# A change to a kernel

A Trainium2 kernel in Tile for eight cores. Each change is traced through the code before it is run; then its result is given, and at the end why.

## The inputs

From the reference program:

~~~python
D_MODEL = 1024
BATCH = 1
SEQ = 512
DEPTH = 1
POOL_WINDOWS = (2, 4, 8, 16)
N_POOL_GROUPS = 4
POOL_WIDTH = D_MODEL // 2
POOL_GROUP = POOL_WIDTH // N_POOL_GROUPS
POOL_OUT_GROUP = D_MODEL // N_POOL_GROUPS
DN_HEADS = 8
DN_HEAD_DIM = 128
DN_WIDTH = DN_HEADS * DN_HEAD_DIM
CONV_K = 4
CHUNK = 64
D_FF = 4 * D_MODEL
PLE_DIM = 256
LN_EPS = 1e-5
RMS_EPS = 1e-6
L2_EPS = 1e-6
DEEPNORM_ALPHA = (2.0 * DEPTH) ** 0.25
DEEPNORM_BETA = (8.0 * DEPTH) ** -0.25
QKV_WIDTH = 3 * DN_WIDTH
IN_WIDTH = POOL_WIDTH + QKV_WIDTH + DN_WIDTH + DN_HEADS + DN_HEADS + 2 * D_MODEL
SPLIT_POINTS = (
    POOL_WIDTH,
    POOL_WIDTH + QKV_WIDTH,
    POOL_WIDTH + QKV_WIDTH + DN_WIDTH,
    POOL_WIDTH + QKV_WIDTH + DN_WIDTH + DN_HEADS,
    POOL_WIDTH + QKV_WIDTH + DN_WIDTH + 2 * DN_HEADS,
    POOL_WIDTH + QKV_WIDTH + DN_WIDTH + 2 * DN_HEADS + D_MODEL,
)
kernel_name = "hybrid_pool_gdn_deepnorm_ple"
_first_inputs = setup_float32
_narrow_inputs = setup_float32
~~~

The reference program's inputs, by name, type and shape, before any split over the cores:

~~~text
x: bfloat16 [1, 512, 1024]
p: bfloat16 [1, 1, 512, 256]
ln_in_g: bfloat16 [1024]
ln_in_b: bfloat16 [1024]
w_in: bfloat16 [1, 1024, 6672]
pool_w: bfloat16 [1, 4, 128, 256]
pool_scale: bfloat16 [1, 1024]
conv_w: bfloat16 [1, 4, 3072]
a_log: bfloat16 [1, 8]
dt_bias: bfloat16 [1, 8]
o_norm_w: bfloat16 [1, 128]
w_out: bfloat16 [1, 1024, 1024]
ln1_g: bfloat16 [1, 1024]
ln1_b: bfloat16 [1, 1024]
w_up: bfloat16 [1, 1024, 4096]
w_down: bfloat16 [1, 4096, 1024]
ple_gate_w: bfloat16 [1, 1024, 1024]
ple_proj_w: bfloat16 [1, 256, 1024]
ln2_g: bfloat16 [1, 1024]
ln2_b: bfloat16 [1, 1024]
~~~

## The kernel

This version passes the check below. Parts that the changes do not touch are left out, as marked.

~~~python
import numpy as np
import ml_dtypes
from concourse import mybir
import concourse.bass as bass
from concourse.libnrt import PhysicalAddress, get_dma_mask_from_physical, logical_to_physical_core_id
BF = mybir.dt.bfloat16
F32 = mybir.dt.float32
I32 = mybir.dt.int32
AF = mybir.ActivationFunctionType
OP = mybir.AluOpType
ALPHA = 2.0 ** 0.25
GROUPS = [list(range(8))]
# ... lines 13 to 23 left out
def _tables():
# ... lines 25 to 28 left out
    ident = (j == f).astype(np.float32)
    neg = np.where(f < j, -1e30, 0.0)
    masks = []
    for b in LEVELS:
        same = (j // (2 * b)) == (f // (2 * b))
        masks.append(np.where(same & (j % (2 * b) < b) & (f % (2 * b) >= b), -1.0, 0.0))
    hi = np.float32(np.asarray(ALPHA, np.float32).astype(bf))
    lo = np.float32(ALPHA) - hi
    cb = np.concatenate([ident, neg] + masks + [ident * hi, ident * lo], axis=1).astype(bf)
# ... lines 38 to 42 left out
    for w in (2, 4, 8, 16):
        d = f - j
        first = np.where((d >= 0) & (d < w), 1.0 / np.minimum(f + 1, w), 0.0) - ident
        rest = np.where((d >= 0) & (d < w), 1.0 / w, 0.0) - ident
        d2 = f + 128 - j
        prev = np.where((d2 >= 0) & (d2 < w), 1.0 / w, 0.0)
        band.append(np.concatenate([first, rest, prev], axis=1))
    band = np.stack(band).astype(bf)
    return cb, ft, band
class Plan:
# ... lines 53 to 55 left out
    def add(self, eng, dur, fn, deps=(), pr=5, grp=None, at=0.0):
        self.ops.append((eng, dur, fn, tuple(d for d in deps if d is not None), pr, grp, at))
        return len(self.ops) - 1
    def order(self):
# ... lines 60 to 62 left out
        for o in self.ops:
            if o[5] is not None:
                left[o[5]] = left.get(o[5], 0) + 1
        alloc, released, seq = [], {}, []
        todo = set(range(n))
        while todo:
            cand = []
            for i in todo:
                eng, dur, fn, deps, pr, grp, at = self.ops[i]
                if any(end[d] is None for d in deps):
                    continue
                t = max(free.get(eng, 0.0), at)
# ... lines 75 to 81 left out
                cand.append((t, pr - 0.6 if grp in alloc else pr, i))
# ... lines 83 to 94 left out
            eng, dur, fn, deps, pr, grp, at = self.ops[i]
            end[i] = t + dur
            free[eng] = t + dur
            if grp is not None:
                if grp not in alloc:
                    alloc.append(grp)
# ... lines 101 to 103 left out
            seq.append((t, len(seq), i))
# ... lines 105 to 111 left out
def kernel(tc, ins, outs):
    nc = tc.nc
    V, A, T, G, S = nc.vector, nc.scalar, nc.tensor, nc.gpsimd, nc.sync
# ... lines 115 to 128 left out
    def act(out, in_, func, **kw):
# ... lines 130 to 132 left out
        state["ops"].append(ins)
        return ins
    LNEXP, EXPTANH = "natural_log_exp_and_others", "exp_and_others"
    with tc.sbuf_pool(name="sb", bufs=1) as sb, tc.sbuf_pool(name="wk", bufs=2) as wk, \
# ... lines 137 to 155 left out
        def m2t(ph, shape=(128, 512), dt=F32):
            return pm.tile(list(shape), dt, name=f"m2{ph}", tag=f"m2{ph}")
# ... lines 158 to 164 left out
        def bfr(lo, shape):
            n = int(np.prod(shape[1:]))
            return shaped(bfs[:].rearrange("p a b -> p (a b)")[:, lo:lo + n], shape)
# ... lines 168 to 173 left out
        A.dma_start(out=cb[:, 0:128], in_=cb_d[:, 0:128])
        prA = sb.tile([16, 128], BF, name="prA")
        A.dma_start(out=prA[0:8, :], in_=ins["ln_in_g"].rearrange("(k p) -> k p", p=128))
        A.dma_start(out=prA[8:16, :], in_=ins["ln_in_b"].rearrange("(k p) -> k p", p=128))
# ... lines 178 to 198 left out
        A.dma_start(out=cb[:, 128:1408], in_=cb_d[:, 128:1408])
# ... lines 200 to 210 left out
        for ph in range(2):
# ... lines 212 to 214 left out
        wdn = sb.tile([128, 16, 1024], BF, name="wdn")
        wple = sb.tile([128, 2, 1024], BF, name="wple")
        def stream(dst, src):
# ... lines 218 to 220 left out
            last.append(ins_)
# ... lines 222 to 230 left out
        for k in range(16):
            stream(wdn[:, k, :], rows("w_down")[:, k, :])
        ident = cb[:, 0:128]
        neg = cb[:, 128:256]
        aI = [cb[:, 1152:1280], cb[:, 1280:1408]]
# ... lines 236 to 251 left out
        tpa = bfr(0, [128, 16])
# ... lines 253 to 272 left out
        def rsqrt(dst, x, n, v, nm, e):
            y = wk.tile([128, n], F32, name="y" + nm)
            w = wk.tile([128, n], F32, name="w" + nm)
# ... lines 276 to 295 left out
        P = Plan(3)
# ... lines 297 to 304 left out
        def pst(ph):
            if ph not in ps:
                ps[ph] = [m2t(i, (128, 4, 256), BF) for i in range(2)]
# ... lines 308 to 316 left out
        def plan_stats(t, at):
            a = None
            for h in range(2):
                a = P.add("V", 0.6, lambda h=h: V.bn_stats(sts[t][:, 6 * h:6 * h + 6], xs[t][:, 512 * h:512 * h + 512]), [a], t, at=at)
            return P.add("V", 0.08, lambda: V.bn_aggr(mv[:, t, :], sts[t][:]), [a], t)
        def plan_turn(t, rd, pr, deps=()):
# ... lines 323 to 326 left out
            def n1():
                for k in (0, 4, 1, 5, 2, 6, 3, 7):
                    T.transpose(pst(t // 2)[k // 4][:, k % 4, (t % 2) * 128:(t % 2) * 128 + 128], xn[t][:, k * 128:(k + 1) * 128], ident)
# ... lines 330 to 339 left out
        def keep():
            T.matmul(zbank[:, 256:512], wm[:, 0:128], wm[:, 0:256], start=True, stop=True)
        a0, a1 = plan_stats(0, 11.4), plan_stats(1, 12.2)
        su0 = P.add("A", 1.04, lambda: A.activation(junk[:], xs[2], AF.Identity, accum_out=su_[:, 0:1]), [], 2, at=13.0)
        ra = P.add("A", 0.43, lambda: rstd(0, 2), [a0, a1], 0)
        su1 = P.add("A", 1.04, lambda: A.activation(junk[:], xs[2], AF.Square, accum_out=su_[:, 1:2]), [su0, ra], 2)
        na = P.add("A", 0.1, lambda: act(negA[:, 0:1], ad[:, 0:1], AF.Exp), [su1], 3, at=15.0)
# ... lines 347 to 351 left out
        tg = P.add("P", 0.05, lambda: T.transpose(tpa[:], prA[:], ident[0:16, 0:16]), [], 0, at=15.2)
        gt = P.add("V", 0.08, lambda: V.tensor_copy(gbT[:], tpa[:]), [tg], 0)
        fr = {}
        def tb():
            fr["tpb"] = bfr(16, [128, 14])
            T.transpose(fr["tpb"][:], prB[:], ident[0:14, 0:14])
        tb_ = P.add("P", 0.05, tb, [gt], 1, at=17.9)
        pt_ = P.add("V", 0.08, lambda: V.tensor_copy(prT[:], fr["tpb"][:]), [tb_], 1)
        def dgk():
            for n in range(4, 8):
                V.tensor_scalar(dg[:, n, :], ident, prT[:, n:n + 1], None, OP.mult)
# ... lines 363 to 379 left out
        for i, k in enumerate((0, 4, 1, 5, 2, 6, 3, 7)):
            a = P.add("P", mm(256), lambda i=i, k=k: kproj(k, i == 0, i == 7), [a, ev[k]], 1, "kap", at=16.6)
        a = P.add("A", 0.27, lambda: A.copy(raws[1][:, 3:259], bt["kap"][:]), [a], 0, "kap")
# ... lines 383 to 393 left out
        ka = P.add("V", 0.34, lambda: V.scalar_tensor_tensor(kT[:, 0:256], fr["ke"][:], 2.0, bt["kac"][:], OP.mult, OP.mult), [kl], 0, "kac")
        for i in range(70):
            P.add("P", mm(256), keep, [], 99, at=9.1 + 0.13 * i)
        def dgq():
            for n in (0, 1, 2, 3, 8, 9, 10, 11):
                G.tensor_scalar(dg[:, n, :], ident, prT[:, n:n + 1], None, OP.mult)
# ... lines 400 to 406 left out
        def rates2(ph):
            c2 = slice(2 * ph, 2 * ph + 2)
# ... lines 409 to 411 left out
        def plan_rates(ph, deps, pr, lds=None):
# ... lines 413 to 432 left out
        def plan_decay(ph, ld, pr):
            c2 = slice(2 * ph, 2 * ph + 2)
            t = {}
            def d0():
                t["gU"] = wk.tile([128, 2, 128], F32, name="gU", tag="fa")
                for c in range(2):
                    V.tensor_scalar(t["gU"][:, c, :], ut, g[:, 2 * ph + c:2 * ph + c + 1], None, OP.mult)
            a = P.add("V", 0.4, d0, [ld], pr)
# ... lines 441 to 446 left out
            def d2():
                V.tensor_scalar(ngc[:, c2], t["gcp"][:, 0, :], -1.0, None, OP.mult)
                V.tensor_copy(kin[:, 1:4, c2], t["gcp"][:])
                t["gbm"] = wk.tile([128, 2, 128], F32, name="gbm", tag="fb")
                V.tensor_tensor(t["gbm"][:], bt[f"gb{ph}"][:].rearrange("p (c f) -> p c f", c=2), neg.unsqueeze(1).to_broadcast([128, 2, 128]), OP.add)
            c_ = P.add("V", 0.5, d2, [b], pr, f"gb{ph}")
# ... lines 453 to 457 left out
            e = P.add("A", 0.75, d3, [c_], pr)
            eb_.append(P.add("A", 0.27, lambda: act(ebc[:, ph * 256:ph * 256 + 256], bt[f"gb{ph}"][:], AF.Exp), [b, c_], pr + 2, f"gb{ph}"))
            return e
        tanhs = []
        def half_proj(acc, w, lo, n_, pr, grp, at):
            def pj(h, ks):
                for k in ks:
                    T.matmul(acc()[:, h - lo:h - lo + 256], w[:, k, :], hT[:, k, h:h + 256], start=(k == 0), stop=(k == 7))
            a = None
            for h in range(lo, lo + n_, 256):
                for q in range(2):
                    a = P.add("P", 4 * mm(256), lambda h=h, q=q: pj(h, range(4 * q, 4 * q + 4)), [a] + list((ew if h else ev).values()), pr, grp, at=at)
            return a
        def plan_conv(w, n, dst, lo, n_, pr, nm, deps=(), ld=None, at=0.0, dd_=None):
            cs = slice(lo, lo + n_)
            a = None
            gp, gc = (None, None) if nm == "k" else (nm + "p", nm + "c")
            def bank(x):
                if nm != "k":
                    return tile_of(nm + x, (128, n_))
                if "k" not in bt:
                    bt["k"] = m2t(1, (128, 2, 256))
                return bt["k"][:, "pc".index(x), :]
            a = half_proj(lambda: bank("p"), w, lo, n_, pr, gp, at)
            raw = raws[n]
            a = P.add("A", 0.48 if n_ == 512 else 0.27, lambda: A.copy(raw[:, 3 + lo:3 + lo + n_], bank("p")[:]), [a], pr, gp)
            def cv(js):
                acc = bank("c")
                for j in js:
# ... lines 487 to 494 left out
            tanhs.append(a)
            return P.add("V", 0.6 if n_ == 512 else 0.34, lambda: V.scalar_tensor_tensor(dst[:, cs], t["th"][:], 1.0, bank("c")[:], OP.add, OP.mult), [a], pr, gc)
        idb = ident.unsqueeze(1).to_broadcast([128, 2, 128])
        dms = {}
        def plan_keys(ph, kd, ed, pr):
            cs = slice(ph * 256, ph * 256 + 256)
            c2 = slice(2 * ph, 2 * ph + 2)
            t = {}
            def s0():
                t["sq"] = wk.tile([128, 256], BF, name="sqk")
                V.tensor_tensor(t["sq"][:], kT[:, cs], kT[:, cs], OP.mult)
            a = P.add("V", 0.2, s0, [kd], pr)
            def s1():
                t["KK"] = [sml([128, 128]) for _ in range(2)]
                for c in range(2):
                    sl = slice((2 * ph + c) * 128, (2 * ph + c + 1) * 128)
                    T.matmul(t["KK"][c], kT[:, sl], kT[:, sl], start=True, stop=True)
# ... lines 512 to 535 left out
            def s5():
                inv[ph] = m2t(ph, (128, 2, 2, 128))
                for c in range(2):
                    T.matmul(inv[ph][:, 0, c, :], D[:, 0, 2 * ph + c, :], ident, start=True, stop=True)
            a = P.add("P", 2 * mm(128), s5, [a], pr)
            def s6():
                y0 = wk.tile([128, 2, 2, 128], BF, name=f"yz{ph}")
# ... lines 543 to 546 left out
        def plan_level(ph, n, y, z, pr):
# ... lines 548 to 552 left out
            a = P.add("P", 2 * mm(128), l0, [y, dms.get((ph, n))], pr)
            def l1():
                t["P"] = wk.tile([128, 2, 128], BF, name=f"P{ph}")
                V.tensor_tensor(t["P"][:], inv[ph][:, 0, :, :], idb, OP.add)
# ... lines 557 to 564 left out
            def l3():
                yz[ph] = wk.tile([128, 2, 2, 128], BF, name=f"yz{ph}")
                if n < 6:
                    A.copy(yz[ph][:, 1, :, :], inv[ph][:, 1, :, :])
            y = P.add("A", 0.27 if n < 6 else 0.0, l3, [a], pr)
            def l4():
                if n % 2 != ph:
                    A.copy(yz[ph][:, 0, :, :], zt[ph])
# ... lines 573 to 584 left out
        def plan_expand(ph, deps, pr):
            t = {}
            def e0():
                t["tk"] = bfr(512 + 256 * ph, [128, 2, 128])
                for c in range(2):
                    T.transpose(t["tk"][:, c, :], kT[:, (2 * ph + c) * 128:(2 * ph + c + 1) * 128], ident)
# ... lines 591 to 599 left out
        def plan_queries(deps, ld, pr):
            a = plan_conv(w_q, 0, qT, 0, 512, pr, "q", ew.values(), ld, 20.0, dq)
            t = {}
            def q0():
                for c in range(4):
                    sl = slice(c * 128, (c + 1) * 128)
                    T.matmul(tile_of("QK", (128, 4, 128))[:, c, :], kT[:, sl], qT[:, sl], start=True, stop=True)
# ... lines 607 to 610 left out
            c_ = P.add("A", 0.53, q1, [a] + eb_, pr)
# ... lines 612 to 614 left out
            r.append(P.add("G", 1.1, lambda: G.tensor_tensor(qg[:], qT[:], ebc[:], OP.mult), [a] + eb_, pr))
# ... lines 616 to 619 left out
            d = P.add("P", 0.08, q3, [c_], pr)
            return r + [P.add("V", 0.07, lambda: V.tensor_scalar(eq[:], t["qs"], 1.28e-4, 5.12e-10, OP.mult, OP.add), [d], pr)]
# ... lines 622 to 624 left out
        def plan_gates(c, ld, pr):
            nm = f"g{c}"
            t, a = {}, None
            def g0(ks):
                acc = tile_of(nm, (128, 384))
                for k in ks:
                    T.matmul(acc[:], hT[:, k, c * 128:(c + 1) * 128], w_t[:, k, :, :].rearrange("p a f -> p (a f)"), start=(k == 0), stop=(k == 7))
            for q in range(4):
                a = P.add("P", 2 * mm(384), lambda q=q: g0((2 * q, 2 * q + 1)), [a] + list(ev.values() if c < 2 else list(ew.values()) + tanhs), pr if c < 2 else 2.5, nm, at=25.9)
            def g1():
                t["th"] = wk.tile([128, 256], BF, name="gth")
                act(t["th"][:], bt[nm][:, 0:256], AF.Tanh, scale=0.5)
# ... lines 637 to 639 left out
            def e2():
                t["th"] = wk.tile([128, 256], BF, name="gth")
                act(t["th"][:], t["e"][:], AF.Exp, scale=-1.0)
            u = P.add("A", 0.16, lambda: A.copy(uu[:, c, :], bt[nm][:, 256:384]), [a], pr, nm)
            if c < 2:
                b = P.add("A", 0.27, g1, [a, u, ld], pr, nm)
                tanhs.append(b)
# ... lines 647 to 650 left out
            def g2():
                zs = wk.tile([128, 128], BF, name="zs")
                s_, o_ = (1.0, OP.add) if c < 2 else (2.0, OP.mult)
                V.scalar_tensor_tensor(zs[:], t["th"][:, 0:128], s_, bt[nm][:, 0:128], o_, OP.mult)
                V.scalar_tensor_tensor(Gt[:, c, :], t["th"][:, 128:256], s_, zs[:], o_, OP.mult)
            return u, P.add("V", 0.41, g2, [b, u], pr, nm)
        def plan_ga(ld, pr):
# ... lines 658 to 662 left out
            tanhs.append(b)
# ... lines 664 to 666 left out
        def plan_pooled(ph, us, gad, pr, free):
# ... lines 668 to 670 left out
            def p0():
                dp = zlow
                for c in (2 * ph, 2 * ph + 1):
                    sl = slice(c * 128 - lo, c * 128 + 128 - lo)
                    T.matmul(dp[:, sl], uu[:, c, :], band[:, 0:128] if c == 0 else band[:, 128:256], start=True, stop=(c == 0))
                    if c:
                        T.matmul(dp[:, sl], uu[:, c - 1, :], band[:, 256:384], start=False, stop=True)
            a = P.add("P", 4 * mm(128), p0, us + [free], pr)
            def p1():
                t["dd"] = wk.tile([128, 256], BF, name="dd")
                A.copy(t["dd"][:], zlow)
            a = dds[ph] = P.add("A", 0.27, p1, [a], pr)
            c_ = P.add("P", mm(256), lambda: T.matmul(zlow, pw[:], t["dd"][:], start=True, stop=True), [a], pr)
            return P.add("V", 0.34, lambda: V.tensor_tensor(YA[:, lo:lo + 256], zlow, tas["ta"][:, lo:lo + 256], OP.mult), [c_, gad], pr)
        Vn = sb.tile([128, 4, 128], BF, name="Vn")
        rt = sb.tile([128, 4], F32, name="rt")
        def plan_norms(ph, d):
            c2 = slice(2 * ph, 2 * ph + 2)
# ... lines 689 to 698 left out
        def plan_values(rds, ld, pr):
            a = plan_conv(w_v, 2, vT, 0, 512, pr, "v", ew.values(), ld, 21.5, dq)
            t = {}
            def v0():
                t["tv"] = bfr(0, [128, 4, 128])
                for c in range(4):
                    T.transpose(t["tv"][:, c, :], vT[:, c * 128:(c + 1) * 128], ident)
# ... lines 706 to 710 left out
        def pool_work():
# ... lines 712 to 718 left out
            for i in range(2):
                fin.append(sb.tile([128, 8, 256], BF, name=f"fin{i}", tag=f"xf{i}"))
# ... lines 721 to 727 left out
        def embed():
            ppT = sb.tile([128, 2, 64], BF, name="ppT")
            tpp = sml([128, 2, 64], BF)
            for k in range(2):
                T.transpose(tpp[:, k, :], pp_[:, k * 128:(k + 1) * 128], ident[0:64, 0:64])
            V.tensor_copy(ppT[:], tpp[:])
            for ph in range(2):
                plp = big((128, 256))
                for k in range(2):
                    for q in range(4):
                        T.matmul(plp[32 * q:32 * q + 32, :], ppT[:, k, 32 * ph:32 * ph + 32], wple[:, k, 256 * q:256 * q + 256], start=(k == 0), stop=(k == 1), tile_position=(0, 32 * q))
# ... lines 739 to 746 left out
        def plan_chunk(c, y0d, wd, sd, dep, ln, pr):
            spd = sps.get(c - 1)
            ph, cl = c // 2, c % 2
            sl = slice(c * 128, (c + 1) * 128)
# ... lines 751 to 775 left out
            def c3():
                if c:
                    T.matmul(ot, qg[:, sl], St()[:], start=True, stop=False)
                T.matmul(ot, AT[:, c, :], t["y"][:], start=(c == 0), stop=True)
            a = P.add("P", 0.14, c3, [sd, yd, wd] + dep[0], pr + 1)
            def c4():
                so_ = wk.tile([128, 128], BF, name="so")
# ... lines 783 to 787 left out
            def c5():
                t["og"] = wk.tile([128, 128], BF, name="og")
                V.scalar_tensor_tensor(t["og"][:], ot, t["sm"][:, 1:2], Gt[:, c, :], OP.mult, OP.mult)
            a = P.add("V", 0.26, c5, [a, dep[1][c]], pr + 1)
            def c6():
                t["tr"] = (zbank if ph == 0 else smls)[:, 256 * (1 - ph):256 * (1 - ph) + 64].bitcast(BF) if cl else bfr(512 + 128 * c, [128, 128])
                marks["tr", c] = T.transpose(t["tr"], t["og"][:], ident)
            a = P.add("P", 0.08, c6, [a], pr + 1)
            m0 = mix[ph][:, 4 * cl:4 * cl + 4, :, :]
            def c7():
                V.scalar_tensor_tensor(m0[:, :, 0, :], t["tr"].rearrange("p (a f) -> p a f", a=4), hq[:], YA[:, sl].rearrange("p (a f) -> p a f", a=4), OP.mult, OP.add)
# ... lines 799 to 808 left out
        def plan_scan(ph, zd, sd, dep, kd_, vd, ln, pr):
# ... lines 810 to 822 left out
            for c in cs:
                sd, m = plan_chunk(c, [zd] + vd, wd, sd, dep, ln, pr)
                ms.append(m)
# ... lines 826 to 828 left out
        r0a, _, r0 = plan_rates(0, ev.values(), 1)
# ... lines 830 to 834 left out
        e1_ = plan_decay(1, r1, 3)
        y1, s1 = plan_keys(1, kd, e1_, 3)
        za = zb = None
        for n in range(1, 7):
            y0, za = plan_level(0, n, y0, za, 1)
            y1, zb = plan_level(1, n, y1, zb, 2)
        nd1 = plan_norms(1, s1)
        xds = plan_expand(0, [s0], 4.2), plan_expand(1, [s1], 5)
        qd = plan_queries([s0, s1, kd, ka], ld, 5)
        vd = plan_values([nd0, nd1], ld, 4)
        h1T = [None, None]
        def plan_norm(src, deps, J, n, gb, dst, tag, pr, ln=None, sums=None):
            t = {}
            w = n / 512
            def a0():
                st = wk.tile([128, 6], F32, name=f"st{tag}")
                t["mv"] = wk.tile([128, 2], F32, name=f"mv{tag}")
                V.bn_stats(st[:], src())
                V.bn_aggr(t["mv"][:], st[:])
                V.scalar_tensor_tensor(t["mv"][:, 1:2], t["mv"][:, 0:1], t["mv"][:, 0:1], t["mv"][:, 1:2], OP.mult, OP.add)
            a = P.add("V", 0.6 * w + 0.5, a0, deps, pr) if sums is None else deps[0]
            def a1():
                t["mp"] = sml([128, 2])
                T.matmul(t["mp"], J, (sums() if sums else t["mv"])[:], start=True, stop=True)
            a = P.add("P", 0.12, a1, [a], pr)
            def a2():
                t["mu"] = wk.tile([128, 2], F32, name=f"mu{tag}")
                V.tensor_copy(t["mu"][:], t["mp"])
                t["nv"] = wk.tile([128, 2], F32, name=f"nv{tag}")
                V.scalar_tensor_tensor(t["nv"][:, 0:1], t["mu"][:, 0:1], t["mu"][:, 0:1], t["mu"][:, 1:2], OP.mult, OP.subtract)
            a = P.add("V", 0.33, a2, [a], pr)
            def a3():
                act(t["nv"][:, 1:2], t["nv"][:, 0:1], AF.Ln, scale=-1.0, bias=eps5[:])
                act(t["nv"][:, 1:2], t["nv"][:, 1:2], AF.Exp, scale=-0.5)
            b = P.add("A", 0.45, a3, [a, ln], pr)
            def a4():
                t["t"] = wk.tile([128, n], F32, name=f"t{tag}", tag="fb" if n == 256 else "t1")
                V.scalar_tensor_tensor(t["t"][:], src(), t["mu"][:, 0:1], gb[:, 0, :], OP.subtract, OP.mult)
            a = P.add("V", 0.2 + 0.46 * w, a4, [a], pr)
            return b, P.add("V", 0.2 + 0.46 * w, lambda: V.scalar_tensor_tensor(dst(), t["t"][:], t["nv"][:, 1:2], gb[:, 1, :], OP.mult, OP.add), [a, b], pr)
        accs = {}
        def plan_out(ph, sc, net, pr):
            def r0(h):
                if ("o", ph) not in accs:
                    accs["o", ph] = m2t(ph)
                acc = accs["o", ph]
                for k in range(4):
                    for i in range(2):
                        T.matmul(acc[64 * h:64 * h + 64, 128 * k:128 * k + 128], hloc[:, 4 * h + k, ph, :], aI[i], start=(k == 0 and i == 0), stop=False, tile_position=(0, 64 * h))
            a = None
            if ph == 0:
                def w0():
                    if ("o", 0) not in accs:
                        accs["o", 0] = m2t(0)
                    T.matmul(accs["o", 0][:, 0:256], wm[:, 0:128], wm[:, 0:256], start=True, stop=True)
                for i in range(12):
                    a = P.add("P", mm(256), w0, [sd0, a], 98, at=54.0)
            a = P.add("P", 0.65, lambda: (r0(0), r0(1)), [sc, pool_, a], pr)
            def o0(ks):
                for k in ks:
                    for h in range(2):
                        T.matmul(accs["o", ph][64 * h:64 * h + 64, :], mT[ph][:, k, :], wout[:, k, 512 * h:512 * h + 512], start=False, stop=(k == 7), tile_position=(0, 64 * h))
            for q in range(4):
                a = P.add("P", 0.53, lambda q=q: o0((2 * q, 2 * q + 1)), [a, net], pr)
            return a
        def plan_norm1(ph, a, other, pr):
            t = {}
            def dst():
                t["h1"] = wk.tile([128, 512], BF, name="h1")
                return t["h1"][:]
            lnd, a = plan_norm(lambda: accs["o", ph][:], [a, other], J2, 512, ln1, dst, "1", pr)
            def n1():
                t["tp"] = bfr(512 * ph, (128, 4, 2, 64))
                for j in range(4):
                    T.transpose(t["tp"][:, j, :, :].rearrange("p a f -> p (a f)"), t["h1"][:, 128 * j:128 * j + 128], ident)
                ht = sb.tile([128, 2, 4, 64], BF, name=f"h1T{ph}")
                t["ht"] = ht
                h1T[ph] = ht[:].rearrange("p h j t -> p (h j) t")
            a = P.add("P", 0.27, n1, [a, emb], pr)
            src = lambda: t["tp"][:].rearrange("p j h t -> p h j t")
# ... lines 915 to 921 stand in the diff
                nm = f"up{ph}{q}"
                a = None
                def u0(m, q=q, nm=nm):
                    if not hid:
                        hids = sb.tile([128, 2, 16, 64], BF, name="hids", tag="D")
                        hid.update({i: hids[:, i, :, :] for i in range(2)})
                    mm_ = 8 * q + m
                    for k in range(8):
                        T.matmul(tile_of(nm, (128, 8, 64))[:, m, :], wup[:, k, mm_ * 128:(mm_ + 1) * 128], h1T[ph][:, k, :], start=(k == 0), stop=(k == 7))
                for m in range(8):
                    a = P.add("P", 0.27, lambda m=m, u0=u0: u0(m), [a] + deps, pr, nm, at=WUP)
                t = {}
                def u1(t=t, nm=nm):
                    t["rl"] = wk.tile([128, 8, 64], BF, name="rl")
                    A.activation(t["rl"][:], bt[nm][:], AF.Relu)
                a = P.add("A", 0.48, u1, [a], pr, nm)
                r.append(P.add("V", 0.34, lambda t=t, q=q: V.tensor_tensor(hid[ph][:, 8 * q:8 * q + 8, :], t["rl"][:], t["rl"][:], OP.mult), [a], pr))
            return r
        WUP, WDN, WG = 50.0, [51.0 + 0.8 * k for k in range(16)], [64.0 + 0.8 * k for k in range(8)]
        xo = [sb.tile([128, 256], BF, name=f"xo{i}") for i in range(2)]
# ... lines 942 to 952 stand in the diff
                    for q in range(4):
                        T.matmul(dst[32 * q:32 * q + 32, :], hid[ph][:, k, 32 * w:32 * w + 32], wdn[:, k, 256 * q:256 * q + 256], start=(w == 1 and k == 0), stop=(k == 15), tile_position=(0, 32 * q))
            a = None
            for k in range(8):
                a = P.add("P", 0.27, lambda k=k: d0(1, (2 * k, 2 * k + 1)), [a, hd_[k // 4]], pr, f"pa{ph}", at=WDN[2 * k + 1])
            x = P.add("A", 0.27, lambda: A.copy(xo[ph][:], bt[f"pa{ph}"][:]), [a], 3, f"pa{ph}")
# ... lines 959 to 967 stand in the diff
                yield arm, arm.logical % 8, [_phys(base + r) for r in range(8)]
        def to_partner(ph):
            with tc.collective(replica_groups=GROUPS, shared_outs=[xr[ph][:]], sems=1, alternate_barrier_sems=True) as cc:
                for arm, rk, ph_ in arms():
                    d = ph_[rk ^ 1]
                    mask = get_dma_mask_from_physical(ph_[rk], d)
                    pa = PhysicalAddress.from_phys(d)
                    back = get_dma_mask_from_physical(d, ph_[rk])
                    cc.remote_dma(xr[ph][:], xo[ph][:], remote_sem=cc.sems[0], pid=pa.pnc, routing_id=pa.rid, dma_engine_mask=mask)
                    cc.wait_inc(cc.sems[0], bin(back).count("1"), acquire=[xr[ph][:]])
# ... lines 978 to 1005 stand in the diff
                act(t["th"][:], bt[f"gg{ph}"][:], AF.Tanh, scale=0.5)
            a = P.add("A", 0.27, g3, [a, l1], pr, f"gg{ph}")
            l2 = P.add("A", 1.28, lambda: table(LNEXP), [a], pr)
            def g4():
                t["z"] = wk.tile([128, 256], F32, name="z", tag="fa")
                V.scalar_tensor_tensor(t["z"][:], t["th"][:], 1.0, PL[ph], OP.add, OP.mult)
                t["mv"] = wk.tile([128, 2], F32, name="mv2")
                V.scalar_tensor_tensor(t["z"][:], t["z"][:], 1.0, t["r"][:], OP.mult, OP.add, accum_out=t["mv"][:, 0:1])
            a = P.add("V", 0.82, g4, [a, emb], pr)
            def g5():
                zq = wk.tile([128, 256], BF, name="zq", tag="th")
                V.scalar_tensor_tensor(zq[:], t["z"][:], 1.0, t["z"][:], OP.mult, OP.mult, accum_out=t["mv"][:, 1:2])
            a = P.add("V", 0.34, g5, [a], pr)
            lnd, a = plan_norm(lambda: t["z"][:], [a], J4, 256, ln2, lambda: yo[ph][:], "2", pr, l2, lambda: t["mv"])
            P.add("G", 0.1, lambda: to_first(ph), [a, pool_], pr)
            return lnd
        def to_first(ph):
            f_ = fin[ph]
            with tc.collective(replica_groups=GROUPS, shared_outs=[f_[:]], sems=1, alternate_barrier_sems=True) as cc:
                for arm, rk, ph_ in arms():
                    masks = [get_dma_mask_from_physical(p, ph_[0]) for p in ph_]
                    pa = PhysicalAddress.from_phys(ph_[0])
                    cc.remote_dma(f_[:, rk, :], yo[ph][:], remote_sem=cc.sems[0], pid=pa.pnc, routing_id=pa.rid, dma_engine_mask=masks[rk])
                    if rk == 0:
                        cc.wait_inc(cc.sems[0], sum(bin(m).count("1") for m in masks), acquire=[f_[:]])
            dst = outs[0][0, 256 * ph:256 * ph + 256, :].rearrange("(r t) (q c) -> q t r c", t=32, q=4)
            for q in range(4):
                S.dma_start(out=dst[q], in_=f_[32 * q:32 * q + 32, :, :])
        pool_ = P.add("G", 5.0, pool_work, [s1, nd1], 9)
        gd = [plan_gates(c, ld, 5) for c in range(2)]
        gad = plan_ga(ld, 4.5)
        yda = plan_pooled(0, [u for u, _ in gd], gad, 1, za)
        ln = P.add("A", 1.28, lambda: table(LNEXP), tanhs + [dds[0]], 0)
        sd0, net0 = plan_scan(0, za, None, (qd, [d for _, d in gd], [yda, hd], [u for u, _ in gd]), xds[0], vd[:2], ln, 0.4)
        gd += [plan_gates(c, ln, 2.05) for c in (2, 3)]
        ydb = plan_pooled(1, [u for u, _ in gd[1:]], gad, 1.4, yda)
        _, net1 = plan_scan(1, zb, sd0, (qd, [d for _, d in gd], [ydb, hd], [u for u, _ in gd]), xds[1], vd[2:], ln, 0.5)
        wg = []
        def stream_gate():
            wg.append(sb.tile([128, 8, 1024], BF, name="wg", tag="wf"))
            for k in range(8):
                stream(wg[0][:, k, :], rows("ple_gate_w")[:, k, :])
                after(last[-1], marks["mix", 3], SYNC)
        wgd = P.add("X9", 0.0, stream_gate, [d for _, d in gd] + qd + vd + [gad, kd, ka, net1], 0)
        def embed():
            t = {}
            def b0():
                t["ppT"] = sb.tile([128, 2, 64], BF, name="ppT")
                t["tpp"] = bfr(256, [128, 2, 64])
                for k in range(2):
                    T.transpose(t["tpp"][:, k, :], pp_[:, k * 128:(k + 1) * 128], ident[0:64, 0:64])
            a = P.add("P", 0.12, b0, vd, 3, at=54.0)
            a = P.add("V", 0.13, lambda: V.tensor_copy(t["ppT"][:], t["tpp"]), [a], 3)
            r = []
            for ph in range(2):
                def b1(ph=ph):
                    for k in range(2):
                        for q in range(4):
                            T.matmul(zbank[32 * q:32 * q + 32, 256 * ph:256 * ph + 256], t["ppT"][:, k, 32 * ph:32 * ph + 32], wple[:, k, 256 * q:256 * q + 256], start=(k == 0), stop=(k == 1), tile_position=(0, 32 * q))
                a = P.add("P", 0.4, b1, [a, ydb], 3)
            def b2():
                t["pl"] = sb.tile([128, 512], F32, name="PL")
                A.activation(t["pl"][:], zbank[:], AF.Copy, scale=0.5)
                for ph in range(2):
# ... lines 1070 to 1076 stand in the diff
        lnb_, h1_ = plan_norm1(1, po1, h0, 4)
        u0, u1 = plan_up(0, [h0, zb, pool_], 6), plan_up(1, [h1_, zb], 7)
        o0, x0 = plan_down(0, h0, u0, 8)
        l0 = plan_gate(0, o0, x0, [lna, lnb_], 2)
        o1, x1 = plan_down(1, h1_, u1, 10)
        plan_gate(1, o1, x1, [l0], 2)
        with tc.manual_schedule(engines={mybir.EngineType.DVE, mybir.EngineType.Activation, mybir.EngineType.PE}):
            P.issue()
~~~

## The check

Each version is built for the chip and then run in the instruction-level simulator with its race detector on. The run must end, and the outputs must be finite and agree with the reference within bounds. A version can fail by a data race, a semaphore race, a deadlock, NaN or inf, wrong values, a read of memory that it has not written, or a refusal by the build. The simulator fills memory that was never written with NaN and refuses most reads of bytes that still belong to an earlier tile. Tile gives a tile its slot at its first write; tiles of one tag take their slots in the order in which the code first writes them, while other ready work may be reordered; a deadlock over slots is found when the kernel is built.

## Change 1, to the kernel above

~~~diff
--- before.py
+++ after.py
@@ -915,7 +915,7 @@
             a = P.add("A", 0.27, lambda: A.copy(t["ht"][:, 0, :, :], src()[:, 0, :, :]), [a], pr)
             b = P.add("V", 0.2, lambda: V.tensor_copy(t["ht"][:, 1, :, :], src()[:, 1, :, :]), [a], pr)
             return lnd, b
-        hid = {}
+        hid, hv = {}, {}
         def plan_up(ph, deps, pr):
             r = []
             for q in range(2):
@@ -942,11 +942,15 @@
         xr = [sb.tile([128, 256], BF, name=f"xr{i}") for i in range(2)]
         def plan_down(ph, h1d, hd_, pr):
             def own0():
-                accs["d", ph] = m2t(ph, (128, 256))
+                if ph == 0:
+                    accs["d", ph] = d_ = m2t(ph, (128, 256))
+                    hv[ph] = [d_[:, 0:128], d_[:, 128:256]]
+                else:
+                    hv[ph] = [m2t(1 - j, (128, 128))[:] for j in range(2)]
                 for k in range(8):
                     for i in range(2):
                         q = k // 2
-                        T.matmul(accs["d", ph][32 * q:32 * q + 32, (k % 2) * 128:(k % 2) * 128 + 128], h1T[ph][:, k, 0:32], aI[i], start=(k % 2 == 0 and i == 0), stop=False, tile_position=(0, 32 * q))
+                        T.matmul(hv[ph][k % 2][32 * q:32 * q + 32, :], h1T[ph][:, k, 0:32], aI[i], start=(k % 2 == 0 and i == 0), stop=False, tile_position=(0, 32 * q))
             def d0(w, ks):
                 dst = tile_of(f"pa{ph}", (128, 256)) if w else accs["d", ph]
                 for k in ks:
@@ -959,9 +963,20 @@
             P.add("G", 0.1, lambda: to_partner(ph), [x], 3)
             net = P.add(f"Y{ph}", 1.7, lambda: None, [x], 3)
             a = P.add("P", 0.3, own0, [a, h1d], pr + 1)
-            for k in range(8):
-                a = P.add("P", 0.27, lambda k=k: d0(0, (2 * k, 2 * k + 1)), [a], pr + 1)
-            return a, net
+            if ph == 0:
+                for k in range(8):
+                    a = P.add("P", 0.27, lambda k=k: d0(0, (2 * k, 2 * k + 1)), [a], pr + 1)
+                return a, net
+            def dh(j, ks):
+                for k in ks:
+                    for q in range(4):
+                        T.matmul(hv[ph][j][32 * q:32 * q + 32, :], hid[ph][:, k, 0:32], wdn[:, k, 256 * q + 128 * j:256 * q + 128 * j + 128], start=False, stop=(k == 15), tile_position=(0, 32 * q))
+            r = []
+            for j in range(2):
+                for k in range(4):
+                    a = P.add("P", 0.27, lambda j=j, k=k: dh(j, range(4 * k, 4 * k + 4)), [a], pr + 1)
+                r.append(a)
+            return r, net
         def arms():
             for arm in tc.SwitchCoreId([mybir.EngineType.Pool], n=128):
                 base = arm.logical - arm.logical % 8
@@ -978,28 +993,36 @@
         yo = [sb.tile([128, 256], BF, name=f"yo{i}") for i in range(2)]
         def plan_gate(ph, own, net, pre, pr):
             t = {}
-            def g0():
-                t["r"] = wk.tile([128, 256], BF, name="r")
-                V.tensor_tensor(t["r"][:], accs["d", ph][:], xr[ph][:], OP.add)
-            a = P.add("V", 0.34, g0, [own, net], pr)
-            def g1():
-                t["tp"] = bfr(256 * ph, (128, 2, 4, 32))
-                for j in range(2):
-                    T.transpose(t["tp"][:, j, :, :].rearrange("p a f -> p (a f)"), t["r"][:, 128 * j:128 * j + 128], ident)
-                t["rT"] = wk.tile([128, 2, 4, 32], BF, name="rT")
-            if ph:
-                for _ in range(8):
-                    P.add("P", 0.13, keep, [own], pr)
-            a = P.add("P", 0.13, g1, [a, emb], pr)
-            b = P.add("A", 0.16, lambda: A.copy(t["rT"][:, 0, :, :], t["tp"][:, 0, :, :]), [a], pr)
-            c_ = P.add("V", 0.13, lambda: V.tensor_copy(t["rT"][:, 1, :, :], t["tp"][:, 1, :, :]), [b], pr)
+            def g0(js):
+                if "r" not in t:
+                    t["r"] = wk.tile([128, 256], BF, name="r")
+                    t["tp"] = [bfr(256 * ph + 512 * j * ph + 128 * j * (1 - ph), (128, 4, 32)) for j in range(2)]
+                    t["rT"] = wk.tile([128, 2, 4, 32], BF, name="rT")
+                sl = slice(128 * js[0], 128 * js[-1] + 128)
+                V.tensor_tensor(t["r"][:, sl], hv[ph][js[0]] if ph else accs["d", ph][:], xr[ph][:, sl], OP.add)
+            def g1(js):
+                for j in js:
+                    T.transpose(t["tp"][j].rearrange("p a f -> p (a f)"), t["r"][:, 128 * j:128 * j + 128], ident)
+            def g1c(js):
+                for j in js:
+                    V.tensor_copy(t["rT"][:, j, :, :], t["tp"][j])
             def g2(ks):
                 for k in ks:
                     for q in range(4):
                         T.matmul(tile_of(f"gg{ph}", (128, 256))[32 * q:32 * q + 32, :], t["rT"][:, k % 2, k // 2, :], wg[0][:, k, 256 * q:256 * q + 256], start=(k == 0), stop=(k == 7), tile_position=(0, 32 * q))
             a = None
-            for k in range(4):
-                a = P.add("P", 0.29, lambda k=k: g2((2 * k, 2 * k + 1)), [a, b, c_, wgd], pr, f"gg{ph}", at=WG[2 * k + 1])
+            for js, o in (((0, 1), own),) if ph == 0 else (((0,), own[0]), ((1,), own[1])):
+                b = P.add("V", 0.15 + 0.1 * len(js), lambda js=js: g0(js), [o, net], pr)
+                if js == (1,):
+                    for _ in range(2):
+                        P.add("P", 0.13, keep, [o], pr)
+                b = P.add("P", 0.07 * len(js), lambda js=js: g1(js), [b, emb], pr)
+                b = P.add("V", 0.15 * len(js), lambda js=js: g1c(js), [b], pr)
+                ks = [k for k in range(8) if k % 2 in js]
+                if ph:
+                    ks = ([0, 2, 4, 6], [1, 3, 5, 7])[js[0]]
+                for k in range(0, len(ks), 2):
+                    a = P.add("P", 0.29, lambda k=k, ks=ks: g2(ks[k:k + 2]), [a, b, wgd], pr, f"gg{ph}", at=WG[k + 1] if ph == 0 else 0.0)
             l1 = P.add("A", 1.28, lambda: table(EXPTANH), pre, pr)
             def g3():
                 t["th"] = wk.tile([128, 256], BF, name="th")
@@ -1070,7 +1093,7 @@
                     PL[ph] = t["pl"][:, 256 * ph:256 * ph + 256]
             r.append(P.add("A", 0.48, b2, [a], 3))
             return r[0]
-        po0, po1 = plan_out(0, sd0, net0, 2.0), None
+        po0, po1 = plan_out(0, sd0, net0, 1.3), None
         po1 = plan_out(1, po0, net1, 2.2)
         emb = embed()
         lna, h0 = plan_norm1(0, po0, None, 2.0)
~~~

### Trace

1. Hunks in order.
- 915: adds the dict `hv` beside `hid`.
- 942: for phase 0, `own0` keeps one (128,256) PSUM tile of tag `m20` and lists its two halves in `hv[0]`. For phase 1 it makes two (128,128) tiles with `m2t(1 - j, ...)`, tag `m21` for half 0 and `m20` for half 1. The residual matmul now writes `hv[ph][k % 2]`. Its flag `start=(k % 2 == 0 and i == 0)` stays.
- 959: phase 1 gets `dh(j, ks)`, half by half, and returns a list of two ops.
- 978: `plan_gate` splits add, transpose, copy and gate matmul by half; `tp` becomes two `bfr` views; both copies go to V; two `keep` calls replace eight.
- 1070: the priority of `plan_out(0, ...)` goes from 2.0 to 1.3.

2. Phase 0 of `own0`. `d_` is 256 fp32 columns, 1 KiB of a 2 KiB bank. For quadrant q = 0, k = 0, i = 0 the matmul has `start=True`: the bits of this bank × quadrant clear, and columns 0-127 are written. i = 1 adds. k = 1 writes columns 128-255 with `start=False`; those bits were just cleared, so i = 0 overwrites and i = 1 adds. k = 2, 4, 6 do the same for quadrants 1, 2, 3, and k = 7 ends in quadrant 3. The odd half therefore relies on the even half's start in the same bank. `accs["d", 0]` is set, so `d0(0, ...)` finds its tile. Phase 0 is sound.

3. Phase 1 of `own0`. `hv[1][0]` is tag `m21` and `hv[1][1]` is tag `m20`. Two live tiles of different tags do not share a bank, since each PSUM tile is padded to one.
- k = 0, i = 0: `start=True` into `hv[1][0]`, quadrant 0, which clears the bits of that bank only.
- k = 1, i = 0: into `hv[1][1]`, quadrant 0, with `k % 2 == 0` false, so `start=False`.
- k = 3, 5, 7: the same for quadrants 1, 2, 3, always `start=False`.

Does any later matmul start `hv[1][1]`? `dh` has `start=False` for every j and k, and `stop` does not clear bits. No printed instruction starts this tile in any quadrant.

4. What are the bits in that bank? The Trainium skill's page on PSUM says that a `first_mm` matmul clears only the bank it writes, that bits otherwise persist, and that VectorE and ScalarE writes leave them alone. The earlier users of tag `m20` are `pst(0)`, `inv[0]`, `accs["o", 0]` and `accs["d", 0]`. The pool's buffer count is left out. With one buffer the previous tenant is `accs["d", 0]`: step 2 and `d0` wrote columns 0-255 on all four quadrants, so the bits are set. With two buffers the tenant before is `accs["o", 0]`, where `o0` wrote 512 columns on both 64-row halves; bits set as well. Either way columns 0-127, which `hv[1][1]` occupies from the slot's start, have set bits.

5. Consequence: the k = 1, i = 0 matmul adds to what lies there. With one buffer that is columns 0-127 of phase 0's finished residual plus down projection. After `own0` and `dh(1, ...)`, `hv[1][1]` holds stale + correct. The values are finite, of the same size as the wanted ones. `g0((1,))` reads this half, adds `xr[1][:, 128:256]` and puts the sum into `r`, which feeds the gate matmul through `rT` and `z` in `g4`; then the final norm. Half the columns of phase 1 are contaminated, and the norm's statistics over the row with them. This is far beyond rounding.

6. Could it be caught as a stale read instead? The accumulation reads the bytes in the PSUM adder rather than through an operand. Each of these bytes is then written by `hv[1][1]`'s own matmuls before `g0` reads it, so the V read is of the new tile's bytes. Whether the simulator counts the accumulation as a read of an earlier tile is not printed; some chance remains for that form.

7. Does the `m20` wait deadlock? `own0` of phase 1 waits until `g0` of phase 0 has read `accs["d", 0]`. No plan dependency states it. On PE, phase 0's `own0` and `d0` have priority 9, and phase 1's `pa1` chain has 10 with `own0` at 11. The last `pa0` and `pa1` pieces share `at` = WDN[15] = 63.0. After `pa0` ends, the phase 0 chain of 0.3 + 8 × 0.27 = 2.46 goes before the last `pa1` piece. So phase 0's down projection precedes `own0` of phase 1 on PE, and `g0` of phase 0 needs nothing after it. `net` is only a model node; the actual `xr[0]` arrival needs each core's own `pa0`. The rule of the planner is partly left out, yet no cycle appears in the printed lines.

8. Does V read `hv[1][0]` while PE fills `hv[1][1]`? Different tags give different banks, so the overlap is no collision. The `m21` slot's earlier `accs["o", 1]` is last read by norm 1 of phase 1, and `own0` depends on `h1d`, which comes after it.

9. The new `bfr` views: phase 0 takes elements 0-127 and 128-255, phase 1 takes 256-383 and 768-895. `plan_expand` already reaches 512 + 256 + 256 = 1024, so all lie inside. PE writes then V reads of one bank are ordered as same-bank accesses of two engines. `g0` has one PSUM and one SBUF input, legal on V.

10. Gate order in phase 1: ks are 0,2 then 4,6 then 1,3 then 5,7. `start=(k == 0)` comes first and `stop=(k == 7)` last, and the chain `a` keeps that order. `rT` half 0 is written before k even reads it and half 1 before k odd. `wgd` stays in the deps. The `keep` calls write `zbank` as before, tracked against `b2`'s read.

11. Weighing: the missing start on `hv[1][1]` is met on every schedule, because the bits left by `accs["d", 0]`, or with two buffers by `accs["o", 0]`, are set on those columns. Nothing found before it stops the run. The forecast is finite but wrong output in phase 1's tokens, with a refusal of the accumulation as a stale read as the lesser alternative.

Verdict before the run: it gives wrong values (chance of passing: 4 in 100).

### Result

The version read memory that it had not written, or went out of bounds.

~~~text
concourse.bass_interp.WorkerFailure: Worker process crashed during simulation: 3 (exit code 1), 5 (exit code 1), 6 (exit code 1), 7 (exit code 1), 8 (exit code 1)
Worker 3 raised RuntimeError: Attempt to read data for psum tensor m20_1987 (id: 36) accessed memory that's potentially conflicting with
- m20_1533 (line 157, id: 32)
(The other workers' errors are in this exception's `raised`, and on stderr.)
~~~

## Trying a fix

Steps 3 and 4 found the fault; step 6 left this form open. `m20_1987` is likely `hv[1][1]`, whose unstarted k = 1 matmul accumulates over bytes of `m20_1533`. Phase 1's odd k need `start` at i = 0, once per quadrant; phase 0 must keep its shared-bank flag.

~~~diff
--- before.py
+++ after.py
@@ -951,5 +951,5 @@
                     for i in range(2):
                         q = k // 2
-                        T.matmul(hv[ph][k % 2][32 * q:32 * q + 32, :], h1T[ph][:, k, 0:32], aI[i], start=(k % 2 == 0 and i == 0), stop=False, tile_position=(0, 32 * q))
+                        T.matmul(hv[ph][k % 2][32 * q:32 * q + 32, :], h1T[ph][:, k, 0:32], aI[i], start=(i == 0 and (ph == 1 or k % 2 == 0)), stop=False, tile_position=(0, 32 * q))
             def d0(w, ks):
                 dst = tile_of(f"pa{ph}", (128, 256)) if w else accs["d", ph]
~~~

In phase 1 each k now starts its own pair of bank and quadrant: even k in `m21`, odd k in `m20`. No start clears the other half's sums, since the halves lie in different banks, and `dh` only adds. Phase 0 keeps its flags. The instruction count and the tiles do not change. What remains is a second fault hidden behind the stop, such as one in the split gate's `bfr` views, which the printed lines do not show. Chance of passing: 90 in 100.

The patched version passed the check.

The run confirms that the missing start in phase 1 was the fault, and it passed with no added order. The patch cures the fault and gives up nothing of the change; the printed lines show no other place to mend. The parts of the change were not tested alone, and the patched version was not run on a chip. The patch changes only flags of matmuls that write `hv[1][1]`, the one tile of tag `m20` among them, and the refusal is gone, so `m20_1987` is `hv[1][1]`.

## Why change 1 failed

The rule comes from two places. The Trainium skill's PSUM page says that a matmul without `first_mm` adds wherever the written bit is set, and the check refuses most reads of bytes that still belong to an earlier tile. An add has to read its target. Before the change both halves shared one bank, so the even k's start cleared the bits for the odd k too. Without the start, a chip would add stale sums and report no error (not run).

The trace in hindsight. Steps 3 to 5 reach the cause; steps 6 and 11 misjudge its form. Step 4's list of `m20` users also leaves out `pst(1)`, since `pst` makes a tile of each tag for either phase; nothing turns on it. Step 6 says "Whether the simulator counts the accumulation as a read of an earlier tile is not printed", and step 11 then ranks wrong values above a refused read. The check states that most reads of bytes belonging to an earlier tile are refused, and step 5 had just shown the first matmul adding to such bytes. That addition is the read, and it comes before any wrong sum can reach `g0` or an output. Arguing that `g0` reads only the new tile's bytes looked at the wrong reader.

Step 7 was also thin. It shows phase 0's down projection ahead of phase 1's `own0` on PE, but not that phase 0's `g0` is issued on V without waiting for it. The planned times suggest the order: 1.7 for `Y0` plus 0.27 for the copy ends before the 2.46 chain. The patched version states no such dependency and passed, so its planned order does not deadlock.

To carry over. When a PSUM tile is split over two banks, check that each bank and quadrant gets its own starting matmul, since a start clears bits only in the bank it writes. Zeroing the region with VectorE first and starting no matmul there also serves on trn2. In this checker, a first matmul that accumulates onto bytes that still belong to an earlier tile is refused as a stale read before any wrong value appears.
